# A change to a kernel

A Trainium2 kernel in raw Bass. Each change is traced through the code before it is run; then its result is given, and at the end why.

## The inputs

From the reference program:

~~~python
D_MODEL = 1024
BATCH = 1
SEQ = 512
DEPTH = 2
GRID_W = 64
CTX_LEN = 256
HEAD_DIM = 64
SCALE = HEAD_DIM ** -0.5
ROPE_HALF = HEAD_DIM // 2
ROPE_FREQS = HEAD_DIM // 4
ROPE_THETA = 10000.0
Q_BLOCK = 128
A_HEADS = 8
A_KV_HEADS = 2
B_HEADS = 8
B_KV_HEADS = 2
WINDOW = 128
C_HEADS = 8
NA_ROWS = 8
NA_COLS = 16
D_HEADS = 8
DECAY_LORA = 64
ICLR_LORA = 64
GATE_LORA = 128
GN_EPS = 64e-5
RMS_EPS = 1e-6
NEG_INF = -1e30
FFN_HIDDEN = -(-8 * D_MODEL // (3 * 256)) * 256
A_Q = A_HEADS * HEAD_DIM
A_KV = A_KV_HEADS * HEAD_DIM
B_Q = B_HEADS * HEAD_DIM
B_KV = B_KV_HEADS * HEAD_DIM
C_W = C_HEADS * HEAD_DIM
D_W = D_HEADS * HEAD_DIM
EVEN_WIDTHS = (A_Q, A_KV, A_KV, B_Q, B_KV, B_KV)
EVEN_IN = A_Q + 2 * A_KV + B_Q + 2 * B_KV
EVEN_MIX = A_Q + B_Q
D_SHIFT_W = 3 * D_W + DECAY_LORA + ICLR_LORA + GATE_LORA
ODD_IN = 3 * C_W + D_SHIFT_W
ODD_MIX = C_W + D_W
N_EVEN = (DEPTH + 1) // 2
N_ODD = DEPTH // 2
_first_inputs = first_inputs
_narrow_inputs = first_inputs
N_MOD = 6
def setup_inputs(seed=0):
    out = dict(first_inputs(seed))
    for name, value in second_inputs(seed + 1).items():
        if name != "x":
            out[name + "_2"] = value
    return out
def setup_inputs(seed=0):
    import zlib
    import numpy as np
    out = dict(_drawn_inputs(seed))
    spreads = {}
    factors = {'rpb_c': 3.354, 'ln_x_b': 2.758, 'norm_g_2': 3.632, 'ssd_conv_b_2': 7.589, 'ssd_d_2': 8.0}
    for name, (base, spread) in spreads.items():
        noise = np.random.default_rng([zlib.crc32(name.encode()), seed]).standard_normal(out[name].shape)
        drawn = base * np.exp(spread * noise) if base else spread * noise
        out[name] = jnp.asarray(drawn.astype(out[name].dtype))
    for name, factor in factors.items():
        out[name] = (out[name] * factor).astype(out[name].dtype)
    return out
~~~

## The kernel

This version passes the check below. Parts that the changes do not touch are left out, as marked.

~~~python
from contextlib import ExitStack, contextmanager
import numpy as np
# ... lines 3 to 8 stand in the diff
P = 128
D = 1024
KD = D // P
CTX = 256
LAT = 512
TOK = CTX + LAT
FF = 2816
FT = FF // P
HD = 64
EPS = 1e-6
NEG = -1e30
SPANS = ((CTX, LAT), (0, CTX))
SILU_STREAM, CTX_STREAM = 0, 1
@contextmanager
def stage(nc, *names):
    sems = [nc.alloc_semaphore(f"{n}_{nc.next_id()}") for n in names]
    with nc.Block() as block:
        yield (block, *sems)
# ... lines 27 to 37 stand in the diff
    if n // 2 > 1:
        with eng.Fori(1, n // 2) as t:
            for slot in range(2):
# ... lines 41 to 138 stand in the diff
        sb, ps = memory(nc, ctx)
        rows = [sb(f"rows{i}", [P, D]) for i in range(len(jobs))]
        turned = [ps(f"turned{i}", [P, 4, P]) for i in range(4)]
        with stage(nc, "rows_ready", "turned_ready", "turned_used") as (
                block, rows_ready, turned_ready, turned_used):
            @block.sync
            def _(sp):
                for i, (src, t, _) in enumerate(jobs):
                    sp.dma_start(rows[i][:], src[t:t + P, :]).then_inc(rows_ready, 16)
# ... lines 148 to 160 left out
            def _(dve):
                for i, (_, _, c) in enumerate(jobs):
                    for g in range(2):
                        n = 2 * i + g
                        dve.wait_ge(turned_ready, n + 1)
                        nc.vector.tensor_copy(xT[:, 4 * g:4 * g + 4, c:c + P], turned[n % 4][:]).then_inc(turned_used, 1)
# ... lines 167 to 169 left out
        sb, ps = memory(nc, ctx)
# ... lines 171 to 175 left out
            def _(sp):
                for i, (dst, vec, w) in enumerate(jobs):
                    sp.dma_start(rows[i][0:dst.shape[1], 0:w], vec.rearrange("(n p) -> n p", p=w)).then_inc(rows_ready, 16)
# ... lines 179 to 187 left out
            def _(dve):
                for i, (dst, _, w) in enumerate(jobs):
                    n = dst.shape[1]
                    dve.wait_ge(turned_ready, i + 1)
                    nc.vector.tensor_copy(dst[0:w, :], turned[i % 2][0:w, 0:n]).then_inc(turned_used, 1)
def modulation(nc, ident, cond, w, b_cols, modT):
    NC = 512
    steps = 6 * D // NC
    wr = w.rearrange("(k p) n -> p k n", p=P)
    with ExitStack() as ctx:
        sb, ps = memory(nc, ctx)
        wbuf = [sb(f"w{s}", [P, KD, NC]) for s in range(2)]
        row = [sb(f"row{s}", [P, NC]) for s in range(2)]
        acc = [ps(f"acc{s}", [2, NC]) for s in range(2)]
        turned = [ps(f"turned{s}", [P, 4, P]) for s in range(2)]
        with stage(nc, "w_ready0", "w_ready1", "zeroed", "row_ready", "row_copied", "turned_ready", "mod_ready") as (
                block, w_ready0, w_ready1, zeroed, row_ready, row_copied, turned_ready, mod_ready):
            w_ready = (w_ready0, w_ready1)
            @block.gpsimd
            def _(pool):
                for s in range(2):
                    nc.gpsimd.memset(row[s][:], 0.0).then_inc(zeroed, 1)
            @block.sync
            def _(sp):
                def load(i, s, first):
                    if not first:
                        sp.wait_ge(row_ready, i - 1)
                    sp.dma_start(wbuf[s][:], wr[:, :, bass.ds(i * NC, NC)]).then_inc(w_ready[s], 16)
                steps_of(sp, steps, load)
# ... lines 217 to 233 left out
            def _(act):
                def copy(i, s, first):
# ... lines 236 to 243 left out
            def _(dve):
# ... lines 245 to 250 left out
                steps_of(dve, steps, add)
def rms_modulate(nc, xT, dst, ones, gain, modT=None, shift=0, scale=0, spans=SPANS, by_column=False):
    with ExitStack() as ctx:
        sb, ps = memory(nc, ctx)
        square = sb("square", [P, KD, TOK])
        rstd = sb("rstd", [P, TOK])
# ... lines 257 to 267 stand in the diff
            @block.scalar
            def _(act):
                for b, (t0, tn) in enumerate(spans):
                    for k in range(KD):
                        nc.scalar.activation(square[:, k, t0:t0 + tn], xT[:, k, t0:t0 + tn], ACT.Square
                                             ).then_inc(squared, 1)
                act.wait_ge(eps_set, 1)
                for b, (t0, tn) in enumerate(spans):
                    act.wait_ge(summed, b + 1)
                    nc.scalar.activation(std[:, t0:t0 + tn], total[b][:, 0:tn], ACT.Sqrt, bias=eps[:, 0:1],
                                         scale=1.0 / D).then_inc(std_ready, 1)
                if modT is not None:
                    n = 0
                    for b, (t0, tn) in enumerate(spans):
# ... lines 282 to 294 stand in the diff
                    for k in range(KD):
                        pe.wait_ge(squared, b * KD + k + 1)
                        mm = nc.tensor.matmul(total[b][:, 0:tn], ones[:], square[:, k, t0:t0 + tn],
                                              start=(k == 0), stop=(k == KD - 1))
# ... lines 299 to 304 stand in the diff
                    dve.wait_ge(one_plus, 1)
                    for b in range(2):
                        f = nc.vector.tensor_tensor(factor[:, :, b], factor[:, :, b], gain[:], ALU.mult)
                else:
                    for b in range(2):
                        f = nc.vector.tensor_copy(factor[:, :, b], gain[:])
                f.then_inc(factor_ready, 1)
                dve.wait_ge(factor_ready, 1)
                for b, (t0, tn) in enumerate(spans):
                    dve.wait_ge(std_ready, b + 1)
                    nc.vector.reciprocal(rstd[:, t0:t0 + tn], std[:, t0:t0 + tn]).then_inc(rstd_ready, 1)
                    dve.wait_ge(rstd_ready, b + 1)
                    for k in range(KD):
# ... lines 318 to 329 stand in the diff
        rows = [sb(f"rows{i}", [P, D]) for i in range(LAT // P)]
        turned = [ps(f"turned{i}", [P, 4, P]) for i in range(4)]
        with stage(nc, "turned_ready", "turned_used", "stored") as (block, turned_ready, turned_used, stored):
            @block.tensor
            def _(pe):
                for n in range(2 * LAT // P):
# ... lines 336 to 342 left out
            def _(dve):
                for n in range(2 * LAT // P):
                    dve.wait_ge(turned_ready, n + 1)
                    nc.vector.tensor_copy(rows[n // 2][:, n % 2 * 512:n % 2 * 512 + 512], turned[n % 4][:]
                                          ).then_inc(turned_used, 1)
            @block.sync
            def _(sp):
                for i in range(LAT // P):
                    sp.wait_ge(turned_used, 2 * i + 2)
                    sp.dma_start(out[i * P:(i + 1) * P, :], rows[i][:]).then_inc(stored, 16)
                sp.wait_ge(stored, 16 * LAT // P)
def rope(nc, src, dst, row0, tiles, consts, gains=None):
    block_ones, cos, sin = consts
    with ExitStack() as ctx:
        sb, ps = memory(nc, ctx)
        plain = [sb(f"plain{s}", [P, TOK]) for s in range(2)]
        swapped = [sb(f"swapped{s}", [P, TOK]) for s in range(2)]
        square = [sb(f"square{s}", [P, TOK]) for s in range(2)]
        std = [sb(f"std{s}", [P, TOK]) for s in range(2)]
# ... lines 362 to 366 left out
        with stage(nc, "loaded0", "loaded1", "eps_set", "squared", "summed", "std_ready", "rstd_ready", "parts",
# ... lines 368 to 382 left out
            def _(pool):
                nc.gpsimd.memset(eps[:], EPS).then_inc(eps_set, 1)
# ... lines 385 to 434 left out
            def _(pool):
                def store(i, s, first):
                    pool.wait_ge(ready, i + 1)
                    pool.dma_start(dst[bass.ds(i * P + row0, P), :], turned[s][:]).then_inc(stored[s], 16)
# ... lines 439 to 447 left out
        sb, ps = memory(nc, ctx)
# ... lines 449 to 637 left out
                def store(h, s, first):
                    pool.wait_ge(out_copied, (h + 1) * QT)
                    pool.dma_start(mix[bass.ds(h * HD + mix_row, HD), q_min:TOK], outT[s][:, q_min:TOK]
                                   ).then_inc(stored[s], 16)
# ... lines 642 to 654 left out
    def __init__(self, eng, sem, per):
        self.eng, self.sem, self.per, self.k, self.i = eng, sem, per, 0, 0
# ... lines 657 to 664 left out
CH = 64
NCH = TOK // CH
def shift_mix(nc, proj, row0, tiles, mu, mixed):
    W = TOK + 4
    with ExitStack() as ctx:
        sb, _ = memory(nc, ctx)
# ... lines 671 to 690 left out
                def store(i, s, first):
                    pool.wait_ge(ready, i + 1)
                    rows = mixed[bass.ds(i * P, P), :]
                    pool.dma_start(rows[:, 0:CTX], out[s][:, 0:CTX]).then_inc(stored[s], 16)
                    pool.dma_start(rows[:, CTX:TOK], out[s][:, CTX + 2:CTX + 2 + LAT]).then_inc(stored[s], 16)
# ... lines 696 to 715 left out
        sb, ps = memory(nc, ctx)
        tw, ad, sg = sb("tanh_w", [HD, TOK]), sb("ad", [HD, TOK]), sb("sig_g", [P, TOK])
        r, k, v = sb("r", [P, TOK]), sb("k", [P, TOK]), sb("v", [P, TOK])
        ws, asl, gs = sb("w2", [HD, 2, P]), sb("a2", [HD, 2, P]), sb("g2", [P, P])
# ... lines 720 to 886 left out
        sb, ps = memory(nc, ctx)
        ar = [[sb(f"ar{s}{d}", [HD, H, 2, CH]) for d in range(2)] for s in range(2)]
        be = [[sb(f"be{s}{d}", [HD, H, CH]) for d in range(2)] for s in range(2)]
# ... lines 890 to 1134 left out
        sb, ps = memory(nc, ctx)
# ... lines 1136 to 1216 left out
def rwkv_readout(nc, ys, block_ones, ln_w, ln_b, bonus, gate, mix, row0):
    TILES = RW // P
    with ExitStack() as ctx:
        sb, ps = memory(nc, ctx)
        y = [[sb(f"y{s}{n}", [P, LAT]) for n in range(4)] for s in range(2)]
        total, centred, square, std, out = ([sb(f"{n}{s}", [P, LAT]) for s in range(2)]
# ... lines 1223 to 1226 left out
        with stage(nc, "eps_set", "loaded0", "loaded1", "total_ready", "mean_ready", "square_ready", "centred_ready", "var_ready", "std_ready",
# ... lines 1228 to 1240 left out
            def _(pe):
                def step(i, s, first):
                    pe.wait_ge(total_ready, i + 1)
                    nc.tensor.matmul(mean_ps[s][:], block_ones[:], total[s][:], start=True, stop=True).then_inc(mean_ready, 1)
                    pe.wait_ge(square_ready, i + 1)
                    nc.tensor.matmul(var_ps[s][:], block_ones[:], square[s][:], start=True, stop=True).then_inc(var_ready, 1)
                steps_of(pe, TILES, step)
# ... lines 1248 to 1250 left out
                def step(i, s, first):
                    act.wait_ge(centred_ready, i + 1)
                    nc.scalar.activation(square[s][:], centred[s][:], ACT.Square).then_inc(square_ready, 1)
                    act.wait_ge(var_ready, i + 1)
                    nc.scalar.activation(std[s][:], var_ps[s][:], ACT.Sqrt, bias=eps[:, 0:1], scale=1.0 / HD).then_inc(std_ready, 1)
                steps_of(act, TILES, step)
            @block.vector
            def _(dve):
                done = Chain(dve, read_step, 4)
                nc.vector.memset(eps[:], 64e-5).then_inc(eps_set, 1)
                def step(i, s, first):
# ... lines 1262 to 1268 left out
                    dve.wait_ge(std_ready, i + 1)
# ... lines 1270 to 1276 left out
                    nc.vector.tensor_tensor(out[s][:], centred[s][:], y[s][3][:], ALU.mult).then_inc(ready, 1)
                steps_of(dve, TILES, step)
            @block.gpsimd
            def _(pool):
                def store(i, s, first):
                    pool.wait_ge(ready, i + 1)
                    pool.dma_start(mix[bass.ds(i * P + row0, P), CTX:TOK], out[s][:]).then_inc(stored[s], 16)
# ... lines 1284 to 1312 stand in the diff
                op.then_inc(copied, 1)
GH, GK, GV = 4, 64, 128
GKW, GVW = GH * GK, GH * GV
AB_V, AB_LR, AB_Q, AB_R, AB_U, AB_G = 256, 768, 800, 1056, 1568, 2080
def gla_features(nc, proj, gate_w, gate_b, reset, arrays, dec):
    jobs = [(m, d) for m in range(2) for d in range(2)]
    with ExitStack() as ctx:
        sb, ps = memory(nc, ctx)
# ... lines 1321 to 1323 left out
        ones = sb("one", [P, 1])
# ... lines 1325 to 1417 left out
        sb, ps = memory(nc, ctx)
# ... lines 1419 to 1424 left out
        state, scaled = two("state", [GK, GH, GV]), two("scaled", [GK, GH, GV])
# ... lines 1426 to 1543 left out
                def store(i, s, latent, first):
                    pool.wait_ge(o_c, 2 * i + 2)
                    for d in range(2):
                        pool.dma_start(ys[d].rearrange("(h v) t -> v h t", v=GV)[:, :, bass.ds(order(i, d, latent) * CH, CH)],
                                       o[s][d][:]).then_inc(stored[s], 16)
# ... lines 1549 to 1553 left out
        sb, ps = memory(nc, ctx)
        y0, y1, r, square, std, out = ([sb(f"{n}{s}", [P, TOK]) for s in range(2)] for n in ("y0", "y1", "r", "sq", "std", "out"))
# ... lines 1556 to 1573 left out
                def step(i, s, first):
                    pe.wait_ge(squared, i + 1)
                    for t0, tn in ((0, 512), (512, 256)):
                        mm = nc.tensor.matmul(total[s][:, t0:t0 + tn], ones[:], square[s][:, t0:t0 + tn], start=True, stop=True)
                    mm.then_inc(summed, 1)
# ... lines 1579 to 1608 left out
                def store(i, s, first):
                    pool.wait_ge(ready, i + 1)
                    pool.dma_start(mix[bass.ds(i * P, P), :], out[s][:]).then_inc(stored[s], 16)
# ... lines 1612 to 1614 left out
def gmlp(nc, ident, ones, proj, spatial_w, spatial_b, gain, mix):
    G = 4
    NT = TOK // P
    parts = ((0, 512), (512, 256))
    with ExitStack() as ctx:
        sb, ps = memory(nc, ctx)
        u, v = sb("u", [P, G, TOK]), sb("v", [P, G, TOK])
        square = sb("square", [P, G, TOK])
        mean, std, vt = sb("mean", [P, TOK]), sb("std", [P, TOK]), sb("vt", [P, NT, P])
        w, wt, bias = sb("w", [P, G, P]), sb("wt", [P, G, P]), sb("bias", [P, G, P])
# ... lines 1625 to 1633 left out
            def _(sp):
                for dst, row in ((v, AB_G), (u, AB_U)):
                    sp.dma_start(dst[:], proj[row:row + G * P, :].rearrange("(g p) t -> p g t", p=P)).then_inc(loaded, 16)
                sp.dma_start(w[:], spatial_w.rearrange("g t s -> t g s")).then_inc(loaded, 16)
                sp.dma_start(bias[:], spatial_b.rearrange("(o g) t -> o g t", o=1).to_broadcast([P, G, P])).then_inc(loaded, 16)
# ... lines 1639 to 1713 left out
            def _(pool):
                pool.wait_ge(ready, G)
                pool.dma_start(mix[GVW:GVW + G * P, :].rearrange("(g p) t -> p g t", p=P), u[:]).then_inc(stored, 16)
                pool.wait_ge(stored, 16)
SI, SG, SH, SN = 2048, 4, 8, 128
GW = SI // SG
SC = 128
NSC = TOK // SC
SCC = CTX // SC
SSD_B, SSD_C, SSD_DT, SSD_Z = 2048, 2560, 3072, 3136
def conv_silu(nc, proj, tiles, taps, bias, xbc):
    W = TOK + 8
    L0 = CTX + 6
    with ExitStack() as ctx:
        sb, _ = memory(nc, ctx)
        z = [sb(f"z{s}", [P, W]) for s in range(2)]
        acc = [sb(f"acc{s}", [P, W - 4]) for s in range(2)]
# ... lines 1731 to 1764 left out
                def step(i, s, first):
                    act.wait_ge(taps_done, i + 1)
                    if not first:
                        act.wait_ge(stored[s], (i - s) * 16)
                    nc.scalar.activation(out[s][:], acc[s][:], ACT.Silu).then_inc(ready, 1)
# ... lines 1770 to 1774 left out
                def store(i, s, first):
                    pool.wait_ge(ready, i + 1)
                    rows = xbc[bass.ds(i * P, P), :]
                    pool.dma_start(rows[:, 0:CTX], out[s][:, 0:CTX]).then_inc(stored[s], 16)
                    pool.dma_start(rows[:, CTX:TOK], out[s][:, CTX + 4:CTX + 4 + LAT]).then_inc(stored[s], 16)
# ... lines 1780 to 1782 left out
def ssd_steps(nc, ident, proj, dt_bias, a_log, reset, by_token, acum):
    R = 2 * SG * SH
    nac, eac, dtt, drt = by_token
    with ExitStack() as ctx:
        sb, ps = memory(nc, ctx)
        raw, mag, dt, da, c, e, rest = (sb(n, [R, TOK]) for n in ("raw", "mag", "dt", "da", "c", "e", "rest"))
        bias, a, one = sb("bias", [R, 1]), sb("a", [R, 1]), sb("one", [R, 1])
# ... lines 1790 to 1839 left out
            def _(pe):
                pe.wait_ge(all_ready, 1)
                for n, src in enumerate((c, dt, rest)):
                    for k in range(NSC):
                        tr = nc.tensor.transpose(turned[n][:, k, :], src[:, k * SC:(k + 1) * SC], ident[0:R, 0:R])
                    tr.then_inc(turned_ready, 1)
def ssd_groups(nc, ident, mask, by_token, acum, xbc, skip, ys):
# ... lines 1847 to 1851 left out
    with ExitStack() as ctx:
        sb, ps = memory(nc, ctx)
        xf, bf, cf = sb("xf", [P, 4, TOK]), sb("bf", [P, TOK]), sb("cf", [P, TOK])
        xt, bt, cb = sb("xt", [P, NSC, GW]), sb("bt", [P, NSC, SN]), sb("cb", [P, NSC - SCC, SC])
# ... lines 1856 to 1865 left out
        with stage(nc, *names) as (block, *sems):
# ... lines 1867 to 1945 left out
            def _(act):
                def group(g, first):
# ... lines 1948 to 1965 left out
                    for w, (d, j, c) in enumerate(work):
# ... lines 1967 to 1973 left out
                        if j >= SCC:
# ... lines 1975 to 1979 left out
                            for h in range(SH):
                                op = nc.scalar.activation(decay[d][:, h], shifted[d][:, h], ACT.Exp,
                                                          bias=nac[:, c, bass.ds(g * SH + (d * (SG * SH) + h), 1)])
# ... lines 1983 to 1986 left out
            def _(pool):
# ... lines 1988 to 2013 left out
                def store(g, m):
# ... lines 2015 to 2027 left out
            def _(dve):
                V = nc.vector
                def shift(g, first, m):
# ... lines 2031 to 2087 left out
def ssd_readout(nc, ident, ones, ys, proj, gain, out):
    T = GW // P
    with ExitStack() as ctx:
        sb, ps = memory(nc, ctx)
# ... lines 2092 to 2103 stand in the diff
                def load(g, s, first):
                    if not first:
                        sp.wait_ge(gated_ready, T * g - T)
                    for dst, d in ((y0[s], 0), (y1[s], 1)):
                        sp.dma_start(dst[:], ys[d].rearrange("(n p) f -> p n f", p=P)[:, :, bass.ds(g * GW, GW)]).then_inc(loaded[s], 16)
                    sp.dma_start(z[s][:], proj[bass.ds(g * GW + SSD_Z, GW), CTX:TOK].rearrange("(k p) t -> p k t", p=P)).then_inc(loaded[s], 16)
                steps_of(sp, SG, load)
            @block.tensor
            def _(pe):
                def step(g, s, first):
                    pe.wait_ge(sum_ready, g + 1)
                    for k in range(T):
                        if not (first and s == 0):
                            pe.wait_ge(gated_ready, T * g + (k - T + 1))
# ... lines 2118 to 2143 left out
            def _(dve):
                nc.vector.memset(eps[:], EPS).then_inc(eps_set, 1)
                def step(g, s, first):
                    dve.wait_ge(loaded[s], 48 if first else (g - s) * 24 + 48)
                    nc.vector.tensor_tensor(y0[s][:], y0[s][:], y1[s][:], ALU.add).then_inc(sum_ready, 1)
                    dve.wait_ge(silu_ready, g + 1)
                    if not first:
                        dve.wait_ge(ready, g - 1)
                    for k in range(T):
                        dve.wait_ge(turned_ready, T * g + (k + 1))
                        nc.vector.tensor_tensor(gated[s][:, k, :], turned[k][:], z[s][:, k, :], ALU.mult).then_inc(gated_ready, 1)
                    dve.wait_ge(std_ready, g + 1)
# ... lines 2156 to 2166 stand in the diff
SHIFT_MIX, SCALE_MIX, SHIFT_FFN, SCALE_FFN = 0, 1, 3, 4
def gates_of(modT, which):
    return modT[:, KD * which:KD * (which + 1), :]
def load_tables(nc, jobs):
    with stage(nc, "loaded") as (block, loaded):
        @block.sync
        def _(sp):
            for dst, src in jobs:
                sp.dma_start(dst[:], src).then_inc(loaded, 16)
            sp.wait_ge(loaded, 16 * len(jobs))
def on_lanes(vec, n):
    return vec.rearrange("(o n) -> o n", o=1).to_broadcast([P, n])
def build(nc, a, out):
    def dram(name, shape):
        return nc.dram_tensor(name, shape, F32, kind="Internal").ap()
    proj = dram("proj", (5184, TOK))
    mix = dram("mix", (D, TOK))
# ... lines 2184 to 2195 left out
    with ExitStack() as ctx:
        sb, _ = memory(nc, ctx)
        xT = sb("xT", [P, KD, TOK])
        ident, ones, block_ones = sb("ident", [P, P]), sb("ones", [P, P]), sb("block_ones", [P, P])
        load_tables(nc, [(ident, a["identity"]), (ones, a["all_ones"]), (block_ones, a["block_ones"])])
        def block_of(x_parts, c, c_ctx, w_mod, b_mod, gains, mixers, w_ffn_in, w_ffn_out, final):
            load_tokens(nc, xT, ident, x_parts)
            with ExitStack() as inner:
# ... lines 2204 to 2206 left out
                gain = [sb(f"gain{i}", [P, KD]) for i in range(2 * LAYERS)]
                b_cols = [sb(f"b_cols{i}", [P, 6 * KD]) for i in range(LAYERS)]
                modT = [sb(f"modT{i}", [P, 6 * KD, 2]) for i in range(LAYERS)]
                columns(nc, ident, [(cond_cols[:, 0:KD], c), (cond_cols[:, KD:2 * KD], c_ctx), (last_gain, final)]
                        + list(zip(gain, gains)) + [(b_cols[i], b_mod[i]) for i in range(LAYERS)])
                with stage(nc, "silu_done") as (block, silu_done):
                    @block.scalar
                    def _(act):
                        for b in range(2):
                            nc.scalar.activation(cond[:, :, b], cond_cols[:, KD * b:KD * (b + 1)], ACT.Silu)
                for i in range(LAYERS):
                    modulation(nc, ident, cond, w_mod[i], b_cols[i], modT[i])
                for i in range(LAYERS):
# ... lines 2220 to 2243 stand in the diff
                sb, _ = memory(nc, inner)
                cos, sin, gains = sb("cos", [P, TOK]), sb("sin", [P, TOK]), sb("gains", [P, 10])
                window, sinks = sb("window", [P, 4, TOK]), sb("sinks", [P, 8])
                load_tables(nc, [(cos, a["rope_cos"]), (sin, a["rope_sin"]), (window, a["window_mask"]),
# ... lines 2248 to 2251 left out
                    def _(dve):
                        nc.vector.tensor_scalar(sinks[:], sinks[:], -1.0, None, ALU.mult)
# ... lines 2254 to 2296 left out
        def ssd_layer(modT, gain):
            w = a["ssd_w_in_2"][0]
            project(modT, gain, [(w, 0, 3072, SPANS), (w, SSD_DT, 64, SPANS), (w, SSD_Z, SI, SPANS[:1])], by_column=True)
            with ExitStack() as inner:
                sb, _ = memory(nc, inner)
                ssd_gain = sb("ssd_gain", [P, 16])
                with ExitStack() as scan:
                    sb, _ = memory(nc, scan)
                    taps, bias, skip = sb("taps", [P, 5 * 24]), sb("bias", [P, 24]), sb("skip", [P, SG * SH])
                    reset, mask = sb("reset", [P, TOK]), sb("mask", [P, 2, SC])
                    by_token = [sb(f"by_token{n}", [P, NSC, 2 * SG * SH]) for n in range(4)]
                    load_tables(nc, [(reset, a["scan_reset_ssd"]), (mask, a["ssd_mask"]),
                                     (skip, on_lanes(a["ssd_d_2"][0], SG * SH))])
                    columns(nc, ident, [(taps[:, 24 * j:24 * (j + 1)], a["ssd_conv_w_2"][0, j]) for j in range(5)]
                            + [(bias, a["ssd_conv_b_2"][0]), (ssd_gain, a["ssd_norm_g_2"][0])])
# ... lines 2312 to 2320 stand in the diff
        block_of([(a["ctx_2"][0], 0)], a["c_2"][0], a["c_ctx_2"], a["mod_w_2"], a["mod_b_2"],
                 [a["norm_g_2"][0, 0], a["norm_g_2"][0, 1], a["norm_g_2"][1, 0], a["norm_g_2"][1, 1]],
                 (gla_layer, ssd_layer), a["ffn_w_in_2"], a["ffn_w_out_2"], a["final_norm_g_2"])
        store_tokens(nc, xT, ident, out)
def rope_tables():
    t = np.arange(LAT)
# ... lines 2327 to 2348 left out
        before, pos = (j < t, t) if d == 0 else (j > t, 63 - t)
# ... lines 2350 to 2396 left out
~~~

## The check

Each version is built for the chip and then run in the instruction-level simulator with its race detector on. The run must end, and the outputs must be finite and agree with the reference within bounds. A version can fail by a data race, a semaphore race, a deadlock, NaN or inf, wrong values, a read of memory that it has not written, or a refusal by the build. The simulator fills memory that was never written with NaN and refuses most reads of bytes that still belong to an earlier tile.

## Change 1, to the kernel above

~~~diff
--- before.py
+++ after.py
@@ -3,6 +3,7 @@
 import concourse.bass as bass
 from concourse import mybir
 F32 = mybir.dt.float32
+F32R = mybir.dt.float32r
 ALU = mybir.AluOpType
 ACT = mybir.ActivationFunctionType
 AX = mybir.AxisListType.X
@@ -27,11 +28,19 @@
     nc.clear_and_free_semaphores(sems)
     nc.all_engine_barrier()
 def memory(nc, ctx):
-    def sb(name, shape):
-        return ctx.enter_context(nc.sbuf_tensor(f"{name}_{nc.next_id()}", shape, F32))
+    def sb(name, shape, dt=F32):
+        return ctx.enter_context(nc.sbuf_tensor(f"{name}_{nc.next_id()}", shape, dt))
     def ps(name, shape):
         return ctx.enter_context(nc.psum_tensor(f"{name}_{nc.next_id()}", shape, F32))
     return sb, ps
+class Halves:
+    def __init__(self, sb, name, shape):
+        self.shape = shape
+        self.hi, self.lo = sb(f"{name}_hi", shape, F32R), sb(f"{name}_lo", shape, F32R)
+def three_pass(nc, out, w, x, start, stop):
+    nc.tensor.matmul(out, w[0], x[0], start=start, stop=False)
+    nc.tensor.matmul(out, w[0], x[1], start=False, stop=False)
+    return nc.tensor.matmul(out, w[1], x[0], start=False, stop=stop)
 def steps_of(eng, n, body):
     for i in range(min(n, 2)):
         body(i, i, True)
@@ -41,98 +50,134 @@
                 body(2 * t + slot, slot, False)
     if n % 2 and n > 2:
         body(n - 1, 0, False)
-def linear(nc, hT, w, col0, ncols, emit, spans=SPANS):
-    KT = hT.shape[1]
+def steps_ahead(eng, n, pre, body):
+    def step(i, s, first):
+        if not (type(i) is int and i == n - 1):
+            pre(i + 1, 1 - s, type(i) is int and i == 0)
+        body(i, s, first)
+    pre(0, 0, True)
+    for i in range(min(n, 2)):
+        step(i, i, True)
+    m = (n - 1) // 2
+    if m > 1:
+        with eng.Fori(1, m) as t:
+            for slot in range(2):
+                step(2 * t + slot, slot, False)
+    for i in range(max(2, 2 * m), n):
+        step(i, i % 2, False)
+def linear(nc, x, w, col0, ncols, emit, spans=SPANS, x0=0):
+    KT = x.shape[1]
     kind = emit[0]
-    steps = ncols // 256
-    halves = ncols // 2
+    steps = ncols // (P if kind == "swiglu" else 2 * P)
     wr = w.rearrange("(k p) n -> p k n", p=P)
     lo = min(t0 for t0, _ in spans)
     with ExitStack() as ctx:
         sb, ps = memory(nc, ctx)
-        wbuf = [sb(f"w{s}", [P, KT, 256]) for s in range(2)]
-        out = [sb(f"out{s}", [P, TOK]) for s in range(2)]
+        staged = sb("staged", [P, KT, 256])
+        ws = [Halves(sb, f"w{s}", [P, KT, 256]) for s in range(2)]
+        out = [sb(f"out{s}", [P, TOK]) for s in range(2)] if kind != "residual" else None
         acc = [[ps(f"acc{s}{j}", [P, 512]) for j in range(2)] for s in range(4)]
-        with stage(nc, "w_ready0", "w_ready1", "tile_ready", "tile_used", "silu_ready", "stored0", "stored1") as (
-                block, w_ready0, w_ready1, tile_ready, tile_used, silu_ready, stored0, stored1):
-            w_ready, stored = (w_ready0, w_ready1), (stored0, stored1)
+        with stage(nc, "w_landed", "w_hi", "w_ready", "tile_ready", "tile_used", "silu_ready", "hidden_step",
+                   "stored0", "stored1") as (
+                block, w_landed, w_hi, w_ready, tile_ready, tile_used, silu_ready, hidden_step, stored0, stored1):
+            stored = (stored0, stored1)
+            loads = 2 if kind == "swiglu" else 1
             @block.sync
             def _(sp):
                 def load(i, s, first):
-                    if not first:
-                        sp.wait_ge(tile_ready, 2 * i - 2)
+                    if not (first and s == 0):
+                        sp.wait_ge(w_ready, i)
                     if kind == "swiglu":
                         for j in range(2):
-                            sp.dma_start(wbuf[s][:, :, j * P:(j + 1) * P],
-                                         wr[:, :, bass.ds(i * P + (col0 + j * halves), P)]).then_inc(w_ready[s], 16)
+                            sp.dma_start(staged[:, :, j * P:(j + 1) * P],
+                                         wr[:, :, bass.ds(i * P + (col0 + j * emit[2]), P)]).then_inc(w_landed, 16)
                     else:
-                        sp.dma_start(wbuf[s][:], wr[:, :, bass.ds(i * 256 + col0, 256)]).then_inc(w_ready[s], 16)
+                        sp.dma_start(staged[:], wr[:, :, bass.ds(i * 256 + col0, 256)]).then_inc(w_landed, 16)
                 steps_of(sp, steps, load)
-            loads = 2 if kind == "swiglu" else 1
             @block.tensor
             def _(pe):
                 def products(i, s, first):
-                    pe.wait_ge(w_ready[s], 16 * loads if first else (i - s) * (8 * loads) + 16 * loads)
+                    pe.wait_ge(w_ready, i + 1)
                     for j in range(2):
                         if not first:
                             pe.wait_ge(tile_used, 2 * i + (j - 3))
                         for b, (t0, tn) in enumerate(spans):
                             for k in range(KT):
-                                mm = nc.tensor.matmul(acc[2 * s + j][b][:, 0:tn], wbuf[s][:, k, j * P:(j + 1) * P],
-                                                      hT[:, k, t0:t0 + tn], start=(k == 0), stop=(k == KT - 1))
+                                cols, toks = slice(j * P, (j + 1) * P), slice(t0 - x0, t0 - x0 + tn)
+                                mm = three_pass(nc, acc[2 * s + j][b][:, 0:tn],
+                                                (ws[s].hi[:, k, cols], ws[s].lo[:, k, cols]),
+                                                (x.hi[:, k, toks], x.lo[:, k, toks]), k == 0, k == KT - 1)
                         mm.then_inc(tile_ready, 1)
                 steps_of(pe, steps, products)
             @block.vector
             def _(dve):
+                def split_lo(i, s, first):
+                    dve.wait_ge(w_hi, i + 1)
+                    nc.vector.tensor_tensor(ws[s].lo[:], staged[:], ws[s].hi[:].bitcast(F32), ALU.subtract
+                                            ).then_inc(w_ready, 1)
                 def finish(i, s, first):
+                    if kind == "swiglu":
+                        dve.wait_ge(tile_ready, 2 * i + 2)
+                        dve.wait_ge(silu_ready, i + 1)
+                        for b, (t0, tn) in enumerate(spans):
+                            op = nc.vector.tensor_tensor(out[s][:, t0:t0 + tn], acc[2 * s + 1][b][:, 0:tn],
+                                                         out[s][:, t0:t0 + tn], ALU.mult)
+                        op.then_inc(tile_used, 2)
+                        dve.wait_ge(tile_used, 2 * i + 2)
+                        hi = emit[1].hi[:, bass.ds(i, 1), lo:TOK]
+                        nc.vector.tensor_copy(hi, out[s][:, lo:TOK]).then_inc(hidden_step, 1)
+                        dve.wait_ge(hidden_step, 2 * i + 1)
+                        nc.vector.tensor_tensor(emit[1].lo[:, bass.ds(i, 1), lo:TOK], out[s][:, lo:TOK], hi.bitcast(F32),
+                                                ALU.subtract).then_inc(hidden_step, 1)
+                        return
                     for j in range(2):
-                        if kind == "swiglu" and j == 0:
-                            continue
                         dve.wait_ge(tile_ready, 2 * i + (j + 1))
-                        if kind == "swiglu":
-                            dve.wait_ge(silu_ready, i + 1)
                         if kind == "store" and not (first and s == 0):
                             dve.wait_ge(stored[j], 16 * i)
                         for b, (t0, tn) in enumerate(spans):
                             a = acc[2 * s + j][b][:, 0:tn]
                             if kind == "store":
                                 op = nc.vector.tensor_copy(out[j][:, t0:t0 + tn], a)
-                            elif kind == "swiglu":
-                                op = nc.vector.tensor_tensor(emit[1][:, bass.ds(i, 1), t0:t0 + tn],
-                                                             a, out[s][:, t0:t0 + tn], ALU.mult)
                             else:
-                                x = emit[1][:, bass.ds(2 * i + j, 1), t0:t0 + tn]
+                                xt = emit[1][:, bass.ds(2 * i + j, 1), t0:t0 + tn]
                                 op = nc.vector.scalar_tensor_tensor(
-                                    out=x, in0=a, scalar=emit[2][:, bass.ds(2 * i + j, 1), b], in1=x,
+                                    out=xt, in0=a, scalar=emit[2][:, bass.ds(2 * i + j, 1), b], in1=xt,
                                     op0=ALU.mult, op1=ALU.add)
-                        op.then_inc(tile_used, 2 if kind == "swiglu" else 1)
-                steps_of(dve, steps, finish)
+                        op.then_inc(tile_used, 1)
+                steps_ahead(dve, steps, split_lo, finish)
             @block.scalar
             def _(act):
-                def store(i, s, first):
-                    for j in range(2):
-                        act.wait_ge(tile_used, 2 * i + (j + 1))
-                        act.dma_start(emit[1][bass.ds(i * 256 + (emit[2] + j * P), P), lo:TOK],
-                                      out[j][:, lo:TOK]).then_inc(stored[j], 16)
-                def silu(i, s, first):
-                    act.wait_ge(tile_ready, 2 * i + 1)
-                    if not first:
-                        act.wait_ge(tile_used, 2 * i - 2)
-                    for b, (t0, tn) in enumerate(spans):
-                        op = nc.scalar.activation(out[s][:, t0:t0 + tn], acc[2 * s][b][:, 0:tn], ACT.Silu)
-                    op.then_inc(silu_ready, 1)
+                def split_hi(i, s, first):
+                    if not first:
+                        act.wait_ge(tile_ready, 2 * i - 2)
+                    act.wait_ge(w_landed, i * (16 * loads) + 16 * loads)
+                    nc.scalar.copy(ws[s].hi[:], staged[:]).then_inc(w_hi, 1)
+                def finish(i, s, first):
+                    if kind == "store":
+                        for j in range(2):
+                            act.wait_ge(tile_used, 2 * i + (j + 1))
+                            act.dma_start(emit[1][bass.ds(i * 256 + (emit[2] + j * P), P), lo:TOK],
+                                          out[j][:, lo:TOK]).then_inc(stored[j], 16)
+                    if kind == "swiglu":
+                        act.wait_ge(tile_ready, 2 * i + 1)
+                        if not first:
+                            act.wait_ge(hidden_step, 2 * i - 2)
+                        for b, (t0, tn) in enumerate(spans):
+                            op = nc.scalar.activation(out[s][:, t0:t0 + tn], acc[2 * s][b][:, 0:tn], ACT.Silu)
+                        op.then_inc(silu_ready, 1)
+                steps_ahead(act, steps, split_hi, finish)
                 if kind == "store":
-                    steps_of(act, steps, store)
                     for j in range(2):
                         act.wait_ge(stored[j], 16 * steps)
-                if kind == "swiglu":
-                    steps_of(act, steps, silu)
-def swiglu(nc, xT, hT, w_in, w_out, gates, spans):
+def swiglu(nc, xT, x, w_in, w_out, gates, spans):
+    FH = FT // 2
     with ExitStack() as ctx:
         sb, _ = memory(nc, ctx)
-        hidden = sb("hidden", [P, FT, TOK])
-        linear(nc, hT, w_in, 0, 2 * FF, ("swiglu", hidden), spans)
-        linear(nc, hidden, w_out, 0, D, ("residual", xT, gates), spans)
+        hidden = Halves(sb, "hidden", [P, FH, TOK])
+        for half in range(2):
+            f0 = half * FH * P
+            linear(nc, x, w_in, f0, FH * P, ("swiglu", hidden, FF), spans)
+            linear(nc, hidden, w_out[f0:f0 + FH * P, :], 0, D, ("residual", xT, gates), spans)
 def load_tokens(nc, xT, ident, parts):
     jobs = [(src, t, c0 + t) for src, c0 in parts for t in range(0, src.shape[0], P)]
     with ExitStack() as ctx:
@@ -257,11 +302,16 @@
         std = sb("std", [P, TOK])
         eps = sb("eps", [P, 1])
         factor = sb("factor", [P, KD, 2])
-        held = square if by_column else dst
+        held = dst if modT is None else square
         total = [ps(f"total{b}", [P, 512]) for b in range(2)]
         with stage(nc, "squared", "eps_set", "summed", "std_ready", "rstd_ready", "one_plus", "factor_ready",
-                   "scaled") as (block, squared, eps_set, summed, std_ready, rstd_ready, one_plus,
-                                 factor_ready, scaled):
+                   "scaled", "hi_ready") as (block, squared, eps_set, summed, std_ready, rstd_ready, one_plus,
+                                             factor_ready, scaled, hi_ready):
+            def views(half, k, t0, tn):
+                into, source = half[:, k, t0:t0 + tn], held[:, k, t0:t0 + tn]
+                if by_column and t0 == CTX:
+                    return into.rearrange("p (c r) -> p r c", c=64), source.rearrange("p (r c) -> p r c", c=64)
+                return into, source
             @block.gpsimd
             def _(pool):
                 nc.gpsimd.memset(eps[:], EPS).then_inc(eps_set, 1)
@@ -282,13 +332,9 @@
                         for k in range(KD):
                             n += 1
                             act.wait_ge(scaled, n)
-                            into = dst[:, k, t0:t0 + tn]
-                            if by_column and t0 == CTX:
-                                into = into.rearrange("p (c r) -> p r c", c=64)
-                                source = held[:, k, t0:t0 + tn].rearrange("p (r c) -> p r c", c=64)
-                            else:
-                                source = held[:, k, t0:t0 + tn]
-                            nc.scalar.activation(into, source, ACT.Identity, bias=modT[:, KD * shift + k, b:b + 1])
+                            into, source = views(dst.hi, k, t0, tn)
+                            nc.scalar.activation(into, source, ACT.Identity, bias=modT[:, KD * shift + k, b:b + 1]
+                                                 ).then_inc(hi_ready, 1)
             @block.tensor
             def _(pe):
                 for b, (t0, tn) in enumerate(spans):
@@ -299,6 +345,11 @@
                     mm.then_inc(summed, 1)
             @block.vector
             def _(dve):
+                def low_half(b, k, t0, tn):
+                    dve.wait_ge(hi_ready, b * KD + k + 1)
+                    (into, source), (hi, _) = views(dst.lo, k, t0, tn), views(dst.hi, k, t0, tn)
+                    nc.vector.scalar_tensor_tensor(out=into, in0=source, scalar=modT[:, KD * shift + k, b:b + 1],
+                                                   in1=hi.bitcast(F32), op0=ALU.add, op1=ALU.subtract)
                 if modT is not None:
                     nc.vector.tensor_scalar(factor[:], modT[:, KD * scale:KD * (scale + 1), :], 1.0, None, ALU.add
                                             ).then_inc(one_plus, 1)
@@ -318,12 +369,32 @@
                         nc.vector.scalar_tensor_tensor(
                             out=held[:, k, t0:t0 + tn], in0=xT[:, k, t0:t0 + tn], scalar=factor[:, k, b:b + 1],
                             in1=rstd[:, t0:t0 + tn], op0=ALU.mult, op1=ALU.mult).then_inc(scaled, 1)
-def load_columns(nc, hT, dram, lo=0):
-    with stage(nc, "loaded") as (block, loaded):
-        @block.sync
-        def _(sp):
-            sp.dma_start(hT[:, :, lo:TOK], dram.rearrange("(k p) t -> p k t", p=P)[:, :, lo:TOK]).then_inc(loaded, 16)
-            sp.wait_ge(loaded, 16)
+                        if modT is not None and k:
+                            low_half(b, k - 1, t0, tn)
+                    if modT is not None:
+                        low_half(b, KD - 1, t0, tn)
+def load_columns(nc, h, dram, lo=0):
+    KT = h.shape[1]
+    with ExitStack() as ctx:
+        sb, _ = memory(nc, ctx)
+        staged = sb("staged", [P, KT, TOK])
+        with stage(nc, "hi_ready", *(f"loaded{k}" for k in range(0, KT, 2))) as (block, hi_ready, *loaded):
+            @block.sync
+            def _(sp):
+                for k in range(0, KT, 2):
+                    sp.dma_start(staged[:, k:k + 2, lo:TOK],
+                                 dram[k * P:(k + 2) * P, lo:TOK].rearrange("(k p) t -> p k t", p=P)).then_inc(loaded[k // 2], 16)
+            @block.scalar
+            def _(act):
+                for k in range(0, KT, 2):
+                    act.wait_ge(loaded[k // 2], 16)
+                    nc.scalar.copy(h.hi[:, k:k + 2, lo:TOK], staged[:, k:k + 2, lo:TOK]).then_inc(hi_ready, 1)
+            @block.vector
+            def _(dve):
+                for k in range(0, KT, 2):
+                    dve.wait_ge(hi_ready, k // 2 + 1)
+                    nc.vector.tensor_tensor(h.lo[:, k:k + 2, lo:TOK], staged[:, k:k + 2, lo:TOK],
+                                            h.hi[:, k:k + 2, lo:TOK].bitcast(F32), ALU.subtract)
 def store_tokens(nc, xT, ident, out):
     with ExitStack() as ctx:
         sb, ps = memory(nc, ctx)
@@ -1284,29 +1355,37 @@
                 steps_of(pool, TILES, store)
                 for s in range(2):
                     pool.wait_ge(stored[s], 16 * TILES // 2)
-def linear_narrow(nc, hT, w, col0, n, dram, row0, spans=SPANS):
+def linear_narrow(nc, x, w, col0, n, dram, row0, spans=SPANS):
     with ExitStack() as ctx:
         sb, ps = memory(nc, ctx)
-        wb, out = sb("w", [P, KD, n]), sb("out", [n, TOK])
+        staged, out = sb("staged", [P, KD, n]), sb("out", [n, TOK])
+        wh = Halves(sb, "w", [P, KD, n])
         acc = [ps(f"acc{b}", [n, 512]) for b in range(2)]
         lo = min(t0 for t0, _ in spans)
-        with stage(nc, "w_ready", "products", "copied", "stored") as (block, w_ready, products, copied, stored):
+        with stage(nc, "w_landed", "w_hi", "w_ready", "products", "copied", "stored") as (
+                block, w_landed, w_hi, w_ready, products, copied, stored):
             @block.sync
             def _(sp):
-                sp.dma_start(wb[:], w.rearrange("(k p) n -> p k n", p=P)[:, :, col0:col0 + n]).then_inc(w_ready, 16)
+                sp.dma_start(staged[:], w.rearrange("(k p) n -> p k n", p=P)[:, :, col0:col0 + n]).then_inc(w_landed, 16)
                 sp.wait_ge(copied, 1)
                 sp.dma_start(dram[row0:row0 + n, lo:TOK], out[:, lo:TOK]).then_inc(stored, 16)
                 sp.wait_ge(stored, 16)
+            @block.scalar
+            def _(act):
+                act.wait_ge(w_landed, 16)
+                nc.scalar.copy(wh.hi[:], staged[:]).then_inc(w_hi, 1)
             @block.tensor
             def _(pe):
-                pe.wait_ge(w_ready, 16)
+                pe.wait_ge(w_ready, 1)
                 for b, (t0, tn) in enumerate(spans):
                     for k in range(KD):
-                        mm = nc.tensor.matmul(acc[b][:, 0:tn], wb[:, k, :], hT[:, k, t0:t0 + tn],
-                                              start=(k == 0), stop=(k == KD - 1))
+                        mm = three_pass(nc, acc[b][:, 0:tn], (wh.hi[:, k, :], wh.lo[:, k, :]),
+                                        (x.hi[:, k, t0:t0 + tn], x.lo[:, k, t0:t0 + tn]), k == 0, k == KD - 1)
                 mm.then_inc(products, 1)
             @block.vector
             def _(dve):
+                dve.wait_ge(w_hi, 1)
+                nc.vector.tensor_tensor(wh.lo[:], staged[:], wh.hi[:].bitcast(F32), ALU.subtract).then_inc(w_ready, 1)
                 dve.wait_ge(products, 1)
                 for b, (t0, tn) in enumerate(spans):
                     op = nc.vector.tensor_copy(out[:, t0:t0 + tn], acc[b][:, 0:tn])
@@ -2092,12 +2171,15 @@
         y0, y1, z, gated, square = ([sb(f"{n}{s}", [P, 4, 512]) for s in range(2)] for n in ("y0", "y1", "z", "gated", "sq"))
         std = [sb(f"std{s}", [P, LAT]) for s in range(2)]
         eps = sb("eps", [P, 1])
+        scaled_rows = sb("scaled_rows", [P, T, LAT])
         turned = [ps(f"turned{t}", [P, LAT]) for t in range(T)]
+        def row_order(tile):
+            return tile.rearrange("p (r c) -> p c r", c=64)
         total = [ps(f"total{s}", [P, LAT]) for s in range(2)]
         with stage(nc, "eps_set", "loaded0", "loaded1", "sum_ready", "turned_ready", "silu_ready", "gated_ready", "squared",
-                   "summed", "std_ready", "rstd_ready", "ready") as (
+                   "summed", "std_ready", "rstd_ready", "scaled", "hi_ready", "ready") as (
                 block, eps_set, loaded0, loaded1, sum_ready, turned_ready, silu_ready, gated_ready, squared, summed,
-                std_ready, rstd_ready, ready):
+                std_ready, rstd_ready, scaled, hi_ready, ready):
             loaded = (loaded0, loaded1)
             @block.sync
             def _(sp):
@@ -2156,11 +2238,17 @@
                     nc.vector.reciprocal(std[s][:], std[s][:]).then_inc(rstd_ready, 1)
                     dve.wait_ge(rstd_ready, g + 1)
                     for k in range(T):
-                        into = out[:, bass.ds(T * g + k, 1), CTX:TOK].rearrange("p o (r c) -> p (o c) r", c=64)
-                        op = nc.vector.scalar_tensor_tensor(
-                            out=into, in0=gated[s][:, k, :].rearrange("p (c r) -> p c r", r=8), scalar=gain[:, bass.ds(T * g + k, 1)],
-                            in1=std[s][:].rearrange("p (c r) -> p c r", r=8), op0=ALU.mult, op1=ALU.mult)
-                    op.then_inc(ready, 1)
+                        nc.vector.scalar_tensor_tensor(
+                            out=row_order(scaled_rows[:, k, :]), in0=gated[s][:, k, :].rearrange("p (c r) -> p c r", r=8),
+                            scalar=gain[:, bass.ds(T * g + k, 1)], in1=std[s][:].rearrange("p (c r) -> p c r", r=8),
+                            op0=ALU.mult, op1=ALU.mult).then_inc(scaled, 1)
+                    dve.wait_ge(scaled, T * g + T)
+                    hi = out.hi[:, bass.ds(T * g, T), :]
+                    nc.vector.tensor_copy(hi, scaled_rows[:]).then_inc(hi_ready, 1)
+                    dve.wait_ge(hi_ready, g + 1)
+                    nc.vector.tensor_tensor(out.lo[:, bass.ds(T * g, T), :], scaled_rows[:], hi.bitcast(F32), ALU.subtract
+                                            ).then_inc(ready, 1)
+                    dve.wait_ge(ready, g + 1)
                 steps_of(dve, SG, step)
 LAYERS = 2
 GATE_MIX, GATE_FFN = 2, 5
@@ -2220,24 +2308,24 @@
                     spans = SPANS if i < LAYERS - 1 else SPANS[:1]
                     mixers[i](modT[i], gain[2 * i])
                     with ExitStack() as ffn:
-                        hT = memory(nc, ffn)[0]("hT", [P, KD, TOK])
-                        rms_modulate(nc, xT, hT, ones, gain[2 * i + 1], modT[i], SHIFT_FFN, SCALE_FFN, spans)
-                        swiglu(nc, xT, hT, w_ffn_in[i], w_ffn_out[i], gates_of(modT[i], GATE_FFN), spans)
+                        h = Halves(memory(nc, ffn)[0], "h", [P, KD, TOK])
+                        rms_modulate(nc, xT, h, ones, gain[2 * i + 1], modT[i], SHIFT_FFN, SCALE_FFN, spans)
+                        swiglu(nc, xT, h, w_ffn_in[i], w_ffn_out[i], gates_of(modT[i], GATE_FFN), spans)
                 rms_modulate(nc, xT, xT, ones, last_gain, spans=SPANS[:1])
         def project(modT, gain, jobs, by_column=False):
             with ExitStack() as inner:
-                hT = memory(nc, inner)[0]("hT", [P, KD, TOK])
-                rms_modulate(nc, xT, hT, ones, gain, modT, SHIFT_MIX, SCALE_MIX, by_column=by_column)
+                h = Halves(memory(nc, inner)[0], "h", [P, KD, TOK])
+                rms_modulate(nc, xT, h, ones, gain, modT, SHIFT_MIX, SCALE_MIX, by_column=by_column)
                 for w, col0, n, spans in jobs:
                     if n < 256:
-                        linear_narrow(nc, hT, w, col0, n, proj, col0, spans)
+                        linear_narrow(nc, h, w, col0, n, proj, col0, spans)
                     else:
-                        linear(nc, hT, w, col0, n, ("store", proj, col0), spans)
+                        linear(nc, h, w, col0, n, ("store", proj, col0), spans)
         def add_out(modT, w, spans):
             with ExitStack() as inner:
-                hT = memory(nc, inner)[0]("hT", [P, KD, TOK])
-                load_columns(nc, hT, mix, min(t0 for t0, _ in spans))
-                linear(nc, hT, w, 0, D, ("residual", xT, gates_of(modT, GATE_MIX)), spans)
+                h = Halves(memory(nc, inner)[0], "h", [P, KD, TOK])
+                load_columns(nc, h, mix, min(t0 for t0, _ in spans))
+                linear(nc, h, w, 0, D, ("residual", xT, gates_of(modT, GATE_MIX)), spans)
         def attention_layer(modT, gain):
             project(modT, gain, [(a["w_in_even"][0], 0, 1536, SPANS)])
             with ExitStack() as inner:
@@ -2312,9 +2400,9 @@
                     conv_silu(nc, proj, 24, taps, bias, xbc)
                     ssd_steps(nc, ident, proj, a["ssd_dt_bias_2"][0], a["ssd_a_log_2"][0], reset, by_token, acum)
                     ssd_groups(nc, ident, mask, by_token, acum, xbc, skip, ssd_ys)
-                wide = memory(nc, inner)[0]("wide", [P, SI // P, TOK])
+                wide = Halves(memory(nc, inner)[0], "wide", [P, SI // P, LAT])
                 ssd_readout(nc, ident, ones, ssd_ys, proj, ssd_gain, wide)
-                linear(nc, wide, a["ssd_w_out_2"][0], 0, D, ("residual", xT, gates_of(modT, GATE_MIX)), SPANS[:1])
+                linear(nc, wide, a["ssd_w_out_2"][0], 0, D, ("residual", xT, gates_of(modT, GATE_MIX)), SPANS[:1], x0=CTX)
         block_of([(a["ctx"][0], 0), (a["x"][0], CTX)], a["c"][0], a["c_ctx"], a["w_mod"], a["b_mod"],
                  [a["norm_mix"][0], a["norm_ffn"][0], a["norm_mix"][1], a["norm_ffn"][1]],
                  (attention_layer, rwkv_layer), a["w_ffn_in"], a["w_ffn_out"], a["norm_out"])
~~~

### Trace

1. The diff, in order.
   - `F32R` is added, and `sb` takes a dtype.
   - `Halves` holds an F32R `hi` and `lo` tile. `three_pass` issues three matmuls into one output. `steps_ahead` is a new loop driver.
   - `linear` gets one `staged`, two `ws` pairs, optional `out`, and semaphores `w_landed`, `w_hi`, `w_ready`, `hidden_step`.
   - `swiglu` runs in two halves of 11 tiles.
   - `rms_modulate` holds the scaled value in `square` and adds `hi_ready` and `low_half`.
   - `load_columns` stages and splits.
   - `linear_narrow` splits its weights.
   - `ssd_readout` adds `scaled_rows`, `scaled`, `hi_ready`.
   - Callers use `Halves`; `wide` becomes LAT wide, read with `x0=CTX`.

2. `three_pass`: hi·hi carries `start=(k == 0)` and the other two carry False. With k=0 the bits of the bank are cleared once, and passes 2 and 3 add. The last pass takes `stop`. Each `acc[..][b]` is [P,512] fp32, exactly one bank, 8 in all, so no group shares a bank. Both operands are F32R and the output is F32 in PSUM. The dropped lo·lo term is second order. F32R operands come from ACT or DVE writes into F32R tiles, never from a DMA; `hi.bitcast(F32)` reads what was stored.

3. `steps_ahead`, does every index appear once?
   - n=4: m=1, no loop; pre(0), step 0 with pre(1), step 1 with pre(2), then range(2,4), where step 2 does pre(3) and step 3 does none.
   - n=11: m=5, Fori(1,5) gives steps 2..9 with pre 3..10, then step 10 in slot 0.
   - n=12: the loop gives 2..9, then 10 and 11.
   - n=6: the loop gives 2,3, then 4,5.
   - `first` for pre is true only for i=0 and 1. `products` and `load` on `steps_of` cover the same n with the same slots. Closed.

4. `staged` in `linear`. `load` waits `w_ready >= i`. Load 1 waits for 1, raised by DVE's lo(0), which waited `w_hi >= 1` from ACT's copy, so both readers are done. ACT waits `i*(16*loads)+16*loads`: for swiglu 32 at i=0, 64 at i=1. Can a partial count from a later DMA meet it? Load i+1 is gated by `w_ready >= i+1`, behind ACT's full wait for load i. Within a step only the full 32 passes. No semaphore race.

5. `ws[s]` reuse. ACT's `split_hi(i)` waits `tile_ready >= 2*i-2`; at i=2 this is 2, both tiles of step 0. DVE's lo(2) waits `w_hi >= 3`, behind that wait, so PE's reads of the old lo are ordered too. PE waits `w_ready >= i+1`, which covers hi and lo.

6. Deadlock by prefetch? In step i ACT does hi(i+1), then finish(i).
   - hi(i+1) needs products(i-1). That needs lo(i-1), done in DVE step i-2, and `tile_used` from finish(i-3).
   - It also needs load(i+1), so lo(i), from DVE step i-1.
   - DVE step i needs hi(i+2-1), from ACT step i, before ACT's finish(i).
   - Store: DVE finish(i) waits `stored[j] >= 16*i`, issued by ACT finish(i-1), which ACT reaches before hi(i+1).
   - Swiglu: DVE finish(i) needs `silu_ready >= i+1`; ACT's silu i waits `hidden_step >= 2*i-2`, finish(i-2). At i=2 that is 2, at i=10 it is 18. No cycle.

7. Accumulator reuse: PE waits `tile_used >= 2*i+(j-3)`. At i=2 that is 1 and 2. Swiglu adds 2 after its up product; silu of the gate bank preceded it through `silu_ready`. DVE takes one PSUM input per instruction.

8. Swiglu's writes. The product goes into `out[s]`, and `tile_used >= 2*i+2` orders it before the copy to `hi`. `hidden_step >= 2*i+1` orders hi before the subtraction, and the second increment makes 2i+2. ACT rewrites `out[s]` only after `2*i-2`. With lo=256 only columns 256..767 are written and later read with x0=0. The destinations are [P,1,n] against [P,n], a mixture the earlier `tensor_tensor` already used; whether `tensor_copy` takes it rests on the builder.

9. Weight indices: step i of half h loads columns i*128 + h*1408 and the same + 2816; the largest end is 1408+1408+2816 = 5632 = 2·FF. `w_out` rows h*1408..+1408 give k=11, equal to hidden's middle dimension. Residual halves add to `xT` separately; `h` does not depend on `xT` by then.

10. `rms_modulate`. Does writing `square` hit PE's read? DVE span b waits `std_ready >= b+1`, behind `summed >= b+1`, and spans are disjoint. low_half(b,k) waits `hi_ready >= b*KD+k+1`; ACT got there after `scaled` of the same count, so `held` and `hi` are both visible. At k=0 no low half is issued; k=7 issues low 6, and low 7 follows the loop. ACT's first Identity comes after both square roots, which need only PE. Column views are [P,8,64] on all three operands. The final call has `modT` None: `held = dst`, and neither `views` nor `.hi` is used.

11. `load_columns`: semaphores for k=0,2,4,6 give four names, indexed `k // 2` = 0..3; one semaphore per DMA. The DVE read waits `hi_ready >= k//2+1`. `linear_narrow`: landed 16, hi, lo, then PE waits `w_ready >= 1`. The closing writes without increments end at the stage, which holds `nc.all_engine_barrier()`.

12. `ssd_readout`: 14 names, 14 unpacked. `scaled` gains 4 per g and is waited at 4g+4. `hi_ready` is waited at g+1, then `ready` at g+1, so single-buffered `scaled_rows` is free before the next g. `row_order` gives [P,64,8], matching in0 and in1. `ready` still adds one per group, so the printed `dve.wait_ge(ready, g - 1)` keeps its meaning. Some ACT and PE lines are left out; `ready` now rises later than before, which only lengthens any wait on it. `wide` is read at 0..511 by `x0=CTX`.

13. Space per partition, largest case, FFN's second `linear`: xT 24576, h 49152, hidden 67584, staged 11264, ws 45056, constants 1536, small columns about 1440: 200608 bytes. The SBUF page in the Trainium skill gives about 208 KiB usable, 212992. `ssd_readout`: wide 65536, ten tiles 81920, std 4096, scaled_rows 8192, xT 24576 and constants 1536, about 186 KB. Both fit.

14. No fault follows from the printed lines. The riskiest new access is ACT's overwrite of `ws[s].hi` one step ahead of its finish; `act.wait_ge(tile_ready, 2 * i - 2)` closes it. What remains open is the builder's treatment of F32R writes, bitcasts on dynamic slices and the precision of the rounded halves. The forecast is a pass.

Verdict before the run: it passes the check (chance of passing: 84 in 100).

### Result

The version passed the check.

## Why change 1 passed

A near version failed with a semaphore race:

~~~text
SemaphoreRace: Activation (I-4836) waits for semaphore $100 loaded_4824 >= 16, which can be met by SP (I-4829) (incremented it to 16) and also by SP (I-4832) (incremented it to 64): on hardware the wait may pass after either.
~~~

From that version to this one:

~~~diff
--- before.py
+++ after.py
@@ -379,14 +379,14 @@
         sb, _ = memory(nc, ctx)
         staged = sb("staged", [P, KT, TOK])
-        with stage(nc, "loaded", "hi_ready") as (block, loaded, hi_ready):
+        with stage(nc, "hi_ready", *(f"loaded{k}" for k in range(0, KT, 2))) as (block, hi_ready, *loaded):
             @block.sync
             def _(sp):
                 for k in range(0, KT, 2):
                     sp.dma_start(staged[:, k:k + 2, lo:TOK],
-                                 dram[k * P:(k + 2) * P, lo:TOK].rearrange("(k p) t -> p k t", p=P)).then_inc(loaded, 16)
+                                 dram[k * P:(k + 2) * P, lo:TOK].rearrange("(k p) t -> p k t", p=P)).then_inc(loaded[k // 2], 16)
             @block.scalar
             def _(act):
                 for k in range(0, KT, 2):
-                    act.wait_ge(loaded, 16 * KT // 2 if k == KT - 2 else 8 * k + 16)
+                    act.wait_ge(loaded[k // 2], 16)
                     nc.scalar.copy(h.hi[:, k:k + 2, lo:TOK], staged[:, k:k + 2, lo:TOK]).then_inc(hi_ready, 1)
             @block.vector
~~~

The near version broke in `load_columns`. SP issues four loads with no wait between them (k = 0, 2, 4, 6), and ACT consumes each chunk as it lands. The line that keeps it right is `.then_inc(loaded[k // 2], 16)`, paired with `act.wait_ge(loaded[k // 2], 16)`: each semaphore has one DMA, so 16 means that this chunk is complete.

The near version put all four loads on one `loaded` and waited for `8 * k + 16`. For k = 0 that is 16. The message says that `loaded_4824 >= 16` can be met by SP (I-4829), which raised it to 16, and also by SP (I-4832), which raised it to 64. With KT = 8, 64 is the total of four loads, so I-4832 is likely the last.

The message says that the wait may pass after either increment. The Trainium skill's DMA page gives the reason: the engines of a DMA finish independently, so when DMAs in flight share a semaphore, a later one can fill the count before the earlier has landed. ACT could then split stale columns. No chip run is shown.

Elsewhere one semaphore is shared safely. In `linear`, `sp.wait_ge(w_ready, i)` holds back the next load, and the wait inside a step is for the full `16 * loads`.

The trace in hindsight. The forecast was right. Step 11 decided it: "one semaphore per DMA", though it did not spell out what a shared count would allow. Step 4 had that reasoning, for `w_landed`. Step 14 named the `ws[s].hi` overwrite as riskiest; the near run points to `load_columns`.

Step 10 is false in "both square roots, which need only PE": ACT also waits `act.wait_ge(eps_set, 1)`, raised by Pool's memset. The order it argues for still holds.

The counts in steps 3, 6, 9 and 13 recompute, 200608 bytes included. The pass settles for the checker the doubts left in steps 8 and 14: the mixed shapes, the F32R writes, the bitcasts on dynamic slices and the precision of the halves. Step 12 left the omitted PE and ACT lines unread.

To carry over. When a load is cut into several DMAs that are issued without waits and consumed piece by piece, check that each piece has its own semaphore, or that the wait asks for the full total of all DMAs then in flight on it.
